# A change to a kernel

A Trainium2 kernel in Tile. Each change is traced through the code before it is run; then its result is given, and at the end why.

## The inputs

From the reference program:

~~~python
D_MODEL = 1024
BATCH = 1
SEQ = 512
DEPTH = 1
DEC_BATCH = 1
DEC_SEQ = 64
PAST_LEN = 128
CHUNK = 64
Q_BLOCK = 128
EPS = 1e-6
NEG = -1e30
D_MLSTM = D_MODEL
H_M = 4
DH_M = D_MLSTM // H_M
CONV_W = 4
H_A = 8
NOPE = 128
ROPE = 64
V_DIM = 128
Q_LORA = 384
KV_LORA = 256
D_ATT = H_A * V_DIM
ROPE_THETA = 10000.0
ATT_SCALE = (NOPE + ROPE) ** -0.5
SPLITS = (D_MLSTM, D_MLSTM, H_M, H_M, D_MLSTM, D_MLSTM, Q_LORA, KV_LORA, ROPE, D_ATT, D_MODEL, D_MODEL)
N_IN = D_MLSTM * 4 + H_M * 2 + Q_LORA + KV_LORA + ROPE + D_ATT + D_MODEL * 2
kernel_name = "mlstm_mla_gated_hybrid_stream_step"
_drawn_inputs = setup_inputs
def setup_inputs(seed: int = 0) -> dict:
    key = jax.random.key(seed)
    ks = jax.random.split(key, 32)
    f32 = jnp.float32
    def nrm(k, shape, scale):
        return jax.random.normal(k, shape, f32) * scale
    def gain(k, shape):
        return 1.0 + 0.02 * jax.random.normal(k, shape, f32)
    b_i = nrm(ks[0], (DEPTH, H_M), 0.1)
    b_f = jnp.linspace(3.0, 6.0, H_M, dtype=f32)[None, :] + nrm(ks[1], (DEPTH, H_M), 0.1)
    return {
        "x_prompt": nrm(ks[2], (BATCH, SEQ, D_MODEL), 1.0),
        "x_sample": nrm(ks[3], (DEC_BATCH, DEC_SEQ, D_MODEL), 1.0),
        "cache_ckv": nrm(ks[4], (DEPTH, DEC_BATCH, PAST_LEN, KV_LORA), 1.0),
        "cache_kr": nrm(ks[5], (DEPTH, DEC_BATCH, PAST_LEN, ROPE), 1.0),
        "state_conv": nrm(ks[6], (DEPTH, DEC_BATCH, CONV_W - 1, D_MLSTM), 1.0),
        "state_C": nrm(ks[7], (DEPTH, DEC_BATCH, H_M, DH_M, DH_M), 0.5),
        "state_n": nrm(ks[8], (DEPTH, DEC_BATCH, H_M, DH_M), 0.5),
        "state_m": nrm(ks[9], (DEPTH, DEC_BATCH, H_M), 1.0),
        "norm_g": gain(ks[10], (DEPTH, D_MODEL)),
        "w_in": nrm(ks[11], (DEPTH, D_MODEL, N_IN), D_MODEL ** -0.5),
        "b_if": jnp.concatenate([b_i, b_f], axis=-1),
        "conv_w": nrm(ks[12], (DEPTH, CONV_W, D_MLSTM), CONV_W ** -0.5),
        "conv_b": nrm(ks[13], (DEPTH, D_MLSTM), 0.02),
        "wq_m": nrm(ks[14], (DEPTH, H_M, DH_M, DH_M), DH_M ** -0.5),
        "wk_m": nrm(ks[15], (DEPTH, H_M, DH_M, DH_M), DH_M ** -0.5),
        "hnorm_g": gain(ks[16], (DEPTH, H_M, DH_M)),
        "qn_g": gain(ks[17], (DEPTH, Q_LORA)),
        "w_uq": nrm(ks[18], (DEPTH, Q_LORA, H_A * (NOPE + ROPE)), Q_LORA ** -0.5),
        "kvn_g": gain(ks[19], (DEPTH, KV_LORA)),
        "w_ukv": nrm(ks[20], (DEPTH, KV_LORA, H_A * (NOPE + V_DIM)), KV_LORA ** -0.5),
        "g_qn": gain(ks[21], (DEPTH, NOPE)),
        "g_qr": gain(ks[22], (DEPTH, ROPE)),
        "g_kn": gain(ks[23], (DEPTH, NOPE)),
        "g_kr": gain(ks[24], (DEPTH, ROPE)),
        "w_pm": nrm(ks[25], (DEPTH, D_MLSTM, D_MODEL), D_MLSTM ** -0.5),
        "w_pa": nrm(ks[26], (DEPTH, D_ATT, D_MODEL), D_ATT ** -0.5),
        "w_out": nrm(ks[27], (DEPTH, D_MODEL, D_MODEL), D_MODEL ** -0.5),
    }
def setup_inputs(seed=0):
    import zlib
    import numpy as np
    out = dict(_drawn_inputs(seed))
    spreads = {}
    factors = {'cache_kr': 3.616,
     'hnorm_g': 8.0,
     'qn_g': 8.0,
     'kvn_g': 2.88,
     'g_qn': 8.0,
     'g_qr': 8.0,
     'g_kn': 8.0}
    for name, (base, spread) in spreads.items():
        noise = np.random.default_rng([zlib.crc32(name.encode()), seed]).standard_normal(out[name].shape)
        drawn = base * np.exp(spread * noise) if base else spread * noise
        out[name] = __import__('jax').numpy.asarray(drawn.astype(out[name].dtype))
    for name, factor in factors.items():
        out[name] = (out[name] * factor).astype(out[name].dtype)
    return out
~~~

## The kernel

This version passes the check below. Parts that the changes do not touch are left out, as marked.

~~~python
from contextlib import ExitStack
import concourse.bass as bass
from concourse import mybir
from concourse._compat import with_exitstack
F32 = mybir.dt.float32
F32R = mybir.dt.float32r
BF16 = mybir.dt.bfloat16
AF = mybir.ActivationFunctionType
ALU = mybir.AluOpType
AX = mybir.AxisListType
P = 128
D = 1024
SEQ, DEC, PAST = 512, 64, 128
T = SEQ + DEC
TK = SEQ + PAST + DEC
TP = SEQ + P
H_M, DH = 4, 256
H_A, NOPE, ROPE, VD = 8, 128, 64, 128
QL, KL = 384, 256
QH = NOPE + ROPE
KB = D // P
EPS = 1e-6
NEG = -1e30
SCALE = float(QH) ** -0.5
HT = T // 2
START = "X0 A Q X1 C0 X2 B C1 S X3 X4 T0 L T1 T3 C3 C2 C4 T2 R T4 J"
PLAN = "G0 K0 Z0 H0 Z1 K1 H1 G2 G1 Z2 P0 H2 Z3 Z4 H3 G3 K2 P1 H4 G4 Z5 Z6 H5 G5 K3 Z7 P2 H6 H7 G6 G7 P3"
O_X, O_V, O_I, O_O, O_Z = 0, 1024, 2048, 2056, 3080
O_CQ, O_KV, O_ZA, O_GM, O_GA = 4104, 4488, 4808, 5832, 6856
TILES = [(0, 128), (128, 128), (256, 128), (384, 128), (512, 64)]
KTILES = [(0, 128), (128, 128), (256, 128), (384, 128), (512, 128), (640, 64)]
@with_exitstack
def layer(ctx: ExitStack, tc, A, O):
    nc = tc.nc
    act, dve, pool, pe, sp = nc.scalar, nc.vector, nc.gpsimd, nc.tensor, nc.sync
    PSUM = bass.MemoryType.PSUM
    def mkpool(es, name, bufs=1, **kw):
        return es.enter_context(tc.tile_pool(name=name, bufs=bufs, reuse_waits="tile", **kw))
# ... lines 39 to 47 left out
    def MM():
        return [pmm.tile([P, 512], F32, tag="mm", name="mm")[:, 0:HT] for _ in range(2)]
    def SA():
        return psa.tile([P, 512], F32, tag="sa", name="sa")
    def SK():
        return psk.tile([P, 512], F32, tag="sk", name="sk")
    HALVES = (slice(0, HT), slice(HT, T))
    ident = const.tile([P, P], F32, name="ident")
    sp.dma_start(ident, A["ident"])
    mhalf = const.tile([P, 8], F32, name="mhalf")
    dve.memset(mhalf, -0.5)
    def rsqrt_of(dst, ms, n):
        pool.tensor_tensor(dst, ms, mhalf[0:n, 0:dst.shape[-1]], op=ALU.pow)
    cols = const.tile([P, 82], F32, name="cols")
    gqn_c = const.tile([P, 1], F32, name="gqn_c")
    gkn_c = cols[:, 81:82]
    def load_cols(wp):
        rows = wp.tile([82, P], F32, name="rows")
        sp.dma_start(rows[0:24], A["state_conv"].rearrange("j (b p) -> (j b) p", p=P))
        sp.dma_start(rows[24:32], A["hnorm_g"].rearrange("h (e p) -> (h e) p", p=P))
        sp.dma_start(rows[32:64], A["conv_w"].rearrange("j (b p) -> (j b) p", p=P))
        sp.dma_start(rows[64:72], A["conv_b"].rearrange("o (b p) -> (o b) p", p=P))
        sp.dma_start(rows[72:80], A["state_n"].rearrange("h (e p) -> (h e) p", p=P))
        sp.dma_start(rows[80:81], A["g_qn"])
        sp.dma_start(rows[81:82], A["g_kn"])
        cps = SK()
        pe.transpose(cps[:, 0:82], rows, ident[0:82, 0:82])
        dve.tensor_copy(cols, cps[:, 0:82])
        dve.tensor_scalar(gqn_c, cols[:, 80:81], SCALE, None, ALU.mult)
    hhi = hpool.tile([P, KB, T], F32R, name="hhi")
    hlo = hpool.tile([P, KB, T], F32R, name="hlo")
    def split_of(hi, lo, src, eng=None):
        act.copy(hi, src)
        (eng or dve).tensor_tensor(lo, src, hi.bitcast(F32), op=ALU.subtract)
    def wload(srcs, nk, n, wp=None, unit=1024):
        wp = wp or wts
        shp = lambda t: t[:, 0:nk * n].rearrange("p (k c) -> p k c", k=nk)
        raw = shp(wts.tile([P, 6 * QH], F32, tag="raw", name="raw", bufs=2))
        o = 0
        for s in srcs:
            sp.dma_start(raw[:, o:o + s.shape[0] // P], s.rearrange("(k p) c -> p k c", p=P))
            o += s.shape[0] // P
        hi = shp(wp.tile([P, unit], F32R, tag="whi", name="whi", bufs=2))
        lo = shp(wp.tile([P, unit], F32R, tag="wlo", name="wlo", bufs=2))
        split_of(hi, lo, raw)
        return hi, lo
    def gemm_f(ps, w, x, nk, c0=0, k0=0):
        whi, wlo = w
        xhi, xlo = x
        trip = [(a, b, k) for a, b in ((whi, xhi), (whi, xlo), (wlo, xhi)) for k in range(nk)]
        for j, sl in enumerate(HALVES):
            for n, (a, b, k) in enumerate(trip):
                pe.matmul(ps[j], a[:, k0 + k, c0:c0 + P], b[:, k, sl], start=(n == 0), stop=(n == len(trip) - 1))
    def both(hs, ks):
        for i, x in enumerate((hhi, hlo)):
            pool.tensor_copy(hs[:, ks, i * DEC:(i + 1) * DEC], x[:, ks, SEQ:T].bitcast(F32))
    def gemm_s(out, ws, x, t0):
        trip = [(a[:, k], k0 + k) for k0, w in ws for a in w for k in range(a.shape[1])]
        for i, (a, k) in enumerate(trip):
            pe.matmul(out, x[:, k, t0:t0 + P], a, start=(i == 0), stop=(i == len(trip) - 1))
    def gemm_t(out, w, x, nk, t0, L, c0, n):
        whi, wlo = w
        xhi, xlo = x
        trip = [(a, b, k) for a, b in ((whi, xhi), (whi, xlo), (wlo, xhi)) for k in range(nk)]
        for i, (a, b, k) in enumerate(trip):
            pe.matmul(out, b[:, k, t0:t0 + L], a[:, k, c0:c0 + n],
                      start=(i == 0), stop=(i == len(trip) - 1))
    def fold(dst, ps):
        dve.tensor_copy(dst, ps[DEC:P])
        dve.tensor_tensor(dst, dst, ps[0:DEC], op=ALU.add)
    def fblock(wd, col, x):
        w = wload([wd[:, col:col + P]], KB, P)
        ps = MM()
        gemm_f(ps, w, x, KB)
        return ps
    hx = (hhi, hlo)
    acol = gp.tile([P, 5, 4], F32, name="acol")
    wst = gp.tile([P, 5, 4], F32, name="wst")
    emc = gp.tile([P, 5, 4], F32, name="emc")
    decB = gp.tile([P, 5, 4], F32, name="decB")
    gT = gp.tile([P, 2, 5, 4], F32, name="gT")
    dve.memset(gT[64:P, 0, 4], NEG)
    dve.memset(gT[64:P, 1, 4], 100.0)
    gscr = drm.tile([2, 20, P], F32, name="gscr")
    gmscr = drm.tile([KB, P, T], F32, name="gmscr")
    part = pp.tile([P, KB, T], F32, name="part")
    def gm_block(f, tg):
        z = fblock(A["w_in"], O_GM + f * P, hx)
        for j, sl in enumerate(HALVES):
            act.activation(tg[:, sl], z[j], AF.Tanh, scale=0.5)
        sp.dma_start(gmscr[f], tg)
    mla_es = ctx.enter_context(ExitStack())
    mp = mkpool(mla_es, "mla", side="right")
    cqhi = mp.tile([P, 3, T + DEC], F32R, name="cqhi")
    cqlo = mp.tile([P, 3, SEQ], F32R, name="cqlo")
    ckhi = mp.tile([P, 2, TK + DEC], F32R, name="ckhi")
    cklo = mp.tile([P, 2, TK - DEC], F32R, name="cklo")
    krhi = mp.tile([P, TK], F32R, name="krhi")
    krlo = mp.tile([P, TK], F32R, name="krlo")
    cgq = mp.tile([P, 5, ROPE], F32, name="cgq")
    sgq = mp.tile([P, 5, ROPE], F32, name="sgq")
    with ExitStack() as es:
        s0 = mkpool(es, "start0", side="right")
        s1 = mkpool(es, "start", side="right")
        sw = mkpool(es, "startw", side="right")
        s2 = mkpool(es, "start2", side="right")
        nB = s0.tile([P, D], F32, tag="nB", name="nB", bufs=1)
        ones = s0.tile([P, P], F32, name="ones")
        dve.memset(ones, 1.0)
        small = {}
        for name, n in (("qn_g", QL), ("kvn_g", KL), ("g_kr", ROPE), ("g_qr", ROPE), ("b_if", 8)):
            small[name] = s0.tile([P, n], F32, name=name + "_b")
        wrm = s2.tile([P, P], BF16, name="wrm")
        dve.memset(wrm, 0.0)
        wps = SK()
        for _ in range(60):
            pe.matmul(wps[:, 0:P], wrm, wrm, start=True, stop=True)
        cos2 = s2.tile([P, 5, ROPE], F32, name="cos2")
        sin2 = s2.tile([P, 5, ROPE], F32, name="sin2")
        cgk = s2.tile([P, 5, ROPE], F32, name="cgk")
        sgk = s2.tile([P, 5, ROPE], F32, name="sgk")
        gq = s2.tile([P, ROPE], F32, name="gq")
        def load_small():
            for name in list(small)[1:]:
                sp.dma_start(small[name], A[name].rearrange("o d -> (o d)").partition_broadcast(P))
            for tb, src in ((cos2, A["cos2"]), (sin2, A["sin2"])):
                sp.dma_start(tb, src)
            pool.tensor_scalar(gq, small["g_qr"], SCALE, None, ALU.mult)
            for cg, sg, g in ((cgk, sgk, small["g_kr"]), (cgq, sgq, gq)):
                pool.tensor_tensor(cg, cos2, g.unsqueeze(1).broadcast_to([P, 5, ROPE]), op=ALU.mult)
                for a, b in ((0, 32), (32, 0)):
                    pool.tensor_tensor(sg[:, :, a:a + 32], sin2[:, :, a:a + 32],
                                       g[:, b:b + 32].unsqueeze(1).broadcast_to([P, 5, 32]), op=ALU.mult)
        NKV = KL + ROPE
        wB = [sw.tile([P, KB, NKV + 8], F32R, name=f"wB{i}") for i in range(2)]
        wA = [sw.tile([P, KB, QL], F32R, name=f"wA{i}") for i in range(2)]
        hs = s2.tile([P, KB, P], F32R, name="hs")
        rif = s2.tile([P, KB, 8], F32, name="rif")
        def load_a():
            for k0 in range(0, KB, 2):
                raw = (part.rearrange("p f t -> p (f t)")[:, k0 * QL:(k0 + 2) * QL].rearrange("p (k c) -> p k c", k=2) if k0 < 6
                       else s1.tile([P, 2, QL], F32, tag="rawA", name="rawA", bufs=2))
                sp.dma_start(raw, A["w_in"][k0 * P:(k0 + 2) * P, O_CQ:O_CQ + QL].rearrange("(k p) c -> p k c", p=P))
                split_of(wA[0][:, k0:k0 + 2], wA[1][:, k0:k0 + 2], raw)
        def load_b():
            sp.dma_start(rif, A["w_in"][:, O_I:O_I + 8].rearrange("(k p) c -> p k c", p=P))
            split_of(wB[0][:, :, NKV:], wB[1][:, :, NKV:], rif)
            for k0 in range(0, KB, 2):
                raw = s1.tile([P, 2, QL], F32, tag="rawA", name="rawA", bufs=2)
                rv = raw[:, :, 0:NKV]
                sp.dma_start(rv, A["w_in"][k0 * P:(k0 + 2) * P, O_KV:O_KV + NKV].rearrange("(k p) c -> p k c", p=P))
                split_of(wB[0][:, k0:k0 + 2, 0:NKV], wB[1][:, k0:k0 + 2, 0:NKV], rv)
        def rope_t(dst, xr, cg, sg, n, L, eng):
            t = s2.tile([P, ROPE], F32, tag="rt", name="rt", bufs=2)
            eng.tensor_tensor(t[0:L, 0:32], xr[0:L, 32:64], sg[0:L, n, 0:32], op=ALU.mult)
            eng.tensor_tensor(t[0:L, 32:64], xr[0:L, 0:32], sg[0:L, n, 32:64], op=ALU.mult)
            eng.tensor_tensor(dst, xr[0:L], cg[0:L, n], op=ALU.mult)
            eng.tensor_tensor(dst, dst, t[0:L], op=ALU.add)
        def x_tile(n):
            t0, L = TILES[n]
            xt = s1.tile([P, D], F32, tag="xt", name="xt", bufs=3)
            sp.dma_start(xt[0:L], A["x_prompt"][t0:t0 + L] if n < 4 else A["x_sample"])
            if n == 0:
                sp.dma_start(nB, A["norm_g"].rearrange("o d -> (o d)").partition_broadcast(P))
            st = s1.tile([P, 8], F32, tag="st", name="st", bufs=3)
            xs = s1.tile([P, D], F32, tag="xs", name="xs", bufs=1)
            act.activation(xs[0:L], xt[0:L], AF.Square, scale=D ** -0.5, accum_out=st[0:L, 0:1])
            dve.tensor_scalar(st[0:L, 1:2], st[0:L, 0:1], EPS, None, ALU.add)
            rsqrt_of(st[0:L, 2:3], st[0:L, 1:2], L)
            dve.scalar_tensor_tensor(xs[0:L], xt[0:L], st[0:L, 2:3], nB[0:L], ALU.mult, ALU.mult)
            for q in range(2):
                ps = SA()
                for k in range(4):
                    kk = 4 * q + k
                    pe.transpose(ps[:, k * P:(k + 1) * P], xs[:, kk * P:(kk + 1) * P], ident)
                pv = ps.rearrange("p (k t) -> p k t", k=4)[:, :, 0:L]
                qk = slice(4 * q, 4 * q + 4)
# ... lines 225 to 227 left out
        def cq_tile(n):
            t0, L = TILES[n]
            ps = SK()
            cq = ps[0:L, 0:QL]
            cqn = s2.tile([P, QL], F32, tag="cqn", name="cqn", bufs=2)
            if n < 4:
                gemm_t(cq, wA, hx, KB, t0, L, 0, QL)
            else:
                gemm_s(ps[:, 0:QL], [(0, wA)], hs, 0)
                cq = cqn[0:L]
                fold(cq, ps[:, 0:QL])
            sq = s2.tile([P, QL], F32, tag="sq", name="sq", bufs=1)
            s4 = s2.tile([P, 2], F32, tag="s4", name="s4", bufs=2)
            act.activation(sq[0:L], cq, AF.Square, scale=QL ** -0.5, accum_out=s4[0:L, 0:1])
            dve.tensor_scalar(s4[0:L, 1:2], s4[0:L, 0:1], EPS, None, ALU.add)
            rsqrt_of(s4[0:L, 1:2], s4[0:L, 1:2], L)
            dve.scalar_tensor_tensor(cqn[0:L], cq, s4[0:L, 1:2], small["qn_g"][0:L], ALU.mult, ALU.mult)
            ps = SA()
            for k in range(3):
                pe.transpose(ps[:, k * P:(k + 1) * P], cqn[:, k * P:(k + 1) * P], ident)
            pv = ps.rearrange("p (k t) -> p k t", k=4)[:, 0:3, 0:L]
            split_of(cqhi[:, :, t0:t0 + L], cqlo[:, :, t0:t0 + L] if n < 4 else cqhi[:, :, T:], pv)
        def ck_tile(n):
            t0, L = TILES[n]
            ps = SK()
            if n < 4:
                gemm_t(ps[0:L, 0:NKV + 8], wB, hx, KB, t0, L, 0, NKV + 8)
            else:
                gemm_s(ps[:, 0:NKV + 8], [(0, wB)], hs, 0)
                pn = s2.tile([P, QL], F32, tag="cqn", name="cqn", bufs=2)
                fold(pn[0:L, 0:NKV + 8], ps[:, 0:NKV + 8])
                ps = pn
            ck, kr = ps[0:L, 0:KL], ps[0:L, KL:NKV]
            sq = s2.tile([P, QL], F32, tag="sq", name="sq", bufs=1)
            s4 = s2.tile([P, 4], F32, tag="s5", name="s5", bufs=2)
            act.activation(sq[0:L, 0:KL], ck, AF.Square, scale=KL ** -0.5, accum_out=s4[0:L, 0:1])
            act.activation(sq[0:L, 0:ROPE], kr, AF.Square, scale=ROPE ** -0.5, accum_out=s4[0:L, 1:2])
            dve.tensor_scalar(s4[0:L, 2:4], s4[0:L, 0:2], EPS, None, ALU.add)
            rsqrt_of(s4[0:L, 2:4], s4[0:L, 2:4], L)
            ckn = s2.tile([P, KL], F32, tag="ckn", name="ckn", bufs=2)
            dve.scalar_tensor_tensor(ckn[0:L], ck, s4[0:L, 2:3], small["kvn_g"][0:L], ALU.mult, ALU.mult)
            krn = s2.tile([P, ROPE], F32, tag="krn", name="krn", bufs=2)
            dve.tensor_scalar(krn[0:L], kr, s4[0:L, 3:4], None, ALU.mult)
            dve.tensor_tensor(gT[0:L, :, n], ps[0:L, NKV:NKV + 8].rearrange("p (a b) -> p a b", a=2),
                              small["b_if"][0:L].rearrange("p (a b) -> p a b", a=2), op=ALU.add)
            kro = s2.tile([P, 2, ROPE], F32, tag="kro", name="kro", bufs=2)
            rope_t(kro[0:L, 0], krn, cgk, sgk, n, L, pool)
# ... lines 275 to 282 left out
        def latent(ckn, kro, kt0, L):
            ps = SA()
            for k in range(2):
                pe.transpose(ps[:, k * P:(k + 1) * P], ckn[:, k * P:(k + 1) * P], ident)
            pe.transpose(ps[:, 2 * P:3 * P], kro.rearrange("p a b -> p (a b)"), ident)
            pv = ps.rearrange("p (k t) -> p k t", k=4)[:, 0:2, 0:L]
            split_of(ckhi[:, :, kt0:kt0 + L], cklo[:, :, kt0:kt0 + L] if L == P else ckhi[:, :, TK:], pv)
            split_of(krhi[:, kt0:kt0 + L], krlo[:, kt0:kt0 + L], ps[:, 2 * P:2 * P + L])
        def gates():
            gw = s0.tile([P, D], F32, tag="nB", name="gwork", bufs=1)
            g = gw[:, 7 * P:7 * P + 120].rearrange("p (a b) -> p a b", a=6)
            def gt(i):
                return g[:, i].rearrange("p (t h) -> p t h", t=5)
# ... lines 296 to 312 left out
            for q in range(2):
                pe.transpose(ps[0:20, q * P:(q + 1) * P], gT[:, q].rearrange("p t h -> p (t h)"), ident)
            dve.tensor_copy(gr[:, 2:4], ps[0:20, 0:2 * P].rearrange("p (a b) -> p a b", a=2))
            dve.tensor_tensor_scan(bb, ones[0:20], nM, 0.0, ALU.mult, ALU.add)
            dve.tensor_tensor(aa, lm, bb, op=ALU.subtract)
            dve.tensor_tensor_scan(lm, aa, aa, -3.0e38, ALU.max, ALU.max)
            ps = SA()
            pe.transpose(ps[0:1, 0:20], bb[:, P - 1:P], ident[0:20, 0:20])
            pe.transpose(ps[0:1, 32:52], lm[:, P - 1:P], ident[0:20, 0:20])
            rw = gp.tile([1, 6, 20], F32, name="mrows")
            bl, ml, m0, mx, mo, de = (rw[:, i] for i in range(6))
            dve.tensor_copy(bl, ps[0:1, 0:20])
            dve.tensor_copy(ml, ps[0:1, 32:52])
            dve.memset(m0[:, 0:4], 0.0)
            sp.dma_start(m0[:, 16:20], A["state_m"])
            for c in range(5):
                s = slice(4 * c, 4 * c + 4)
# ... lines 330 to 336 left out
            ps = SA()
            pe.matmul(ps[:, 0:20], ones[0:1], de, start=True, stop=True)
            pe.transpose(ps[0:20, 32:33], m0, ident[0:1, 0:1])
            pe.transpose(ps[0:20, 34:35], mx, ident[0:1, 0:1])
            mc = gw[0:20, 7 * P + 120:7 * P + 122]
            act.activation(decB.rearrange("p t h -> p (t h)"), ps[:, 0:20], AF.Exp)
# ... lines 343 to 350 left out
            for q, srow in enumerate((aa, ast, nm)):
                pe.transpose(ps[:, 20 * q:20 * q + 20], srow, ident[0:20, 0:20])
            pv = ps[:, 0:60].rearrange("p (q t h) -> p q t h", q=3, t=5)
            dve.tensor_copy(acol, pv[:, 0])
            act.activation(wst, pv[:, 1], AF.Exp)
            act.activation(emc, pv[:, 2], AF.Exp)
        def past():
            pk = s2.tile([P, KL], F32, tag="ckn", name="ckn", bufs=2)
            sp.dma_start(pk, A["cache_ckv"])
            pr = s2.tile([P, 2, ROPE], F32, tag="kro", name="kro", bufs=2)
            for a in range(2):
                sp.dma_start(pr[:, a], A["cache_kr"])
            latent(pk, pr, SEQ, PAST)
        def load_q():
            sp.dma_start(small["qn_g"], A["qn_g"].rearrange("o d -> (o d)").partition_broadcast(P))
        steps = {"Q": load_q, "X": x_tile, "A": load_a, "S": load_small, "B": load_b, "L": lambda: load_cols(s2), "C": cq_tile,
                 "T": ck_tile, "R": past, "J": gates,
                 "G": lambda f: gm_block(f, s1.tile([P, D], F32, tag="xt", name="tg", bufs=3)[:, 0:T])}
        for tok in START.split():
            steps[tok[0]](*(int(a) for a in tok[1:]))
    with ExitStack() as es:
        hap = mkpool(es, "ha", side="right")
# ... lines 373 to 376 left out
        def q_tile(wq, n, qT, qrT):
            t0, L = TILES[n]
            ps = SK()
            qs = ap.tile([P, 2, QH], F32, tag="qs", name="qs", bufs=2)
            pv = ps[:, 0:2 * QH].rearrange("p (h c) -> p h c", h=2)
# ... lines 382 to 387 left out
            r4 = ap.tile([P, 4], F32, tag="r4", name="r4", bufs=3)
            sq = ap.tile([P, NOPE], F32, tag="sq", name="sq", bufs=1)
            for hh in range(2):
                act.activation(sq[0:L], qs[0:L, hh, 0:NOPE], AF.Square, scale=NOPE ** -0.5, accum_out=r4[0:L, hh:hh + 1])
                act.activation(sq[0:L, 0:ROPE], qs[0:L, hh, NOPE:], AF.Square, scale=ROPE ** -0.5, accum_out=r4[0:L, 2 + hh:3 + hh])
            dve.tensor_scalar(r4[0:L], r4[0:L], EPS, None, ALU.add)
            rsqrt_of(r4[0:L], r4[0:L], L)
            qr = ap.tile([P, 2, ROPE], F32, tag="qr", name="qr", bufs=1)
# ... lines 396 to 399 left out
            t = ap.tile([P, 2, ROPE], F32, tag="rt", name="rt", bufs=1)
            for a, b in ((0, 32), (32, 0)):
                pool.tensor_tensor(t[0:L, :, a:a + 32], xr[0:L, :, b:b + 32],
                                   sgq[0:L, n, a:a + 32].unsqueeze(1).broadcast_to([L, 2, 32]), op=ALU.mult)
            pool.tensor_tensor(qr[0:L], xr[0:L], cgq[0:L, n].unsqueeze(1).broadcast_to([L, 2, ROPE]), op=ALU.mult)
            pool.tensor_tensor(qr[0:L], qr[0:L], t[0:L], op=ALU.add)
            q2 = ap.tile([P, 2, 2, ROPE], F32R, tag="q2", name="q2", bufs=1)
            dve.tensor_copy(q2[0:L, :, 0], qr[0:L])
            dve.tensor_tensor(q2[0:L, :, 1], qr[0:L], q2[0:L, :, 0].bitcast(F32), op=ALU.subtract)
            yield
            ps2 = SK()
            for hh in range(2):
                pe.transpose(ps2[:, hh * P:(hh + 1) * P], qs[:, hh, 0:NOPE], ident)
                pe.transpose(ps2[:, (2 + hh) * P:(3 + hh) * P], q2[:, hh].rearrange("p s c -> p (s c)").bitcast(F32), ident)
            for hh in range(2):
                act.activation(qT[hh][:, t0:t0 + L], ps2[:, hh * P:hh * P + L], AF.Copy, scale=gqn_c)
            dve.tensor_copy(qrT[:, :, t0:t0 + L], ps2.rearrange("p (k t) -> p k t", k=4)[:, 2:4, 0:L])
            yield
        def k_tile(wk, n, kT, v):
            t0, L = KTILES[n]
            ps = SK()
            pv = ps.rearrange("p (h c) -> p h c", h=2)
            kn = ap.tile([P, 2, NOPE], F32, tag="kn", name="kn", bufs=2)
# ... lines 423 to 430 left out
            r2 = ap.tile([P, 2], F32, tag="r2", name="r2", bufs=3)
            sq = ap.tile([P, NOPE], F32, tag="sq", name="sq", bufs=1)
# ... lines 433 to 438 left out
            yield
            ps2 = SK()
            for hh in range(2):
                pe.transpose(ps2[:, hh * P:(hh + 1) * P], kn[:, hh], ident)
            for hh in range(2):
                act.activation(kT[hh][:, t0:t0 + L], ps2[:, hh * P:hh * P + L], AF.Copy, scale=gkn_c)
            yield
        pt5 = aq.tile([P, 2 * P], F32, name="pt5")
        pool.memset(pt5[:, PAST + DEC:2 * P], 0.0)
        def soft(ps, L, n, pt=None):
            pt = aq.tile([P, n], F32, tag=f"P{n}", name=f"P{n}", bufs=1) if pt is None else pt
            sc = ap.tile([P, 4], F32, tag="sc", name="sc", bufs=4)
            dve.tensor_reduce(sc[0:L, 0:1], ps, AX.X, ALU.max, negate=True)
            act.activation(pt[0:L, 0:n], ps, AF.Exp, bias=sc[0:L, 0:1], accum_out=sc[0:L, 1:2])
            dve.reciprocal(sc[0:L, 2:3], sc[0:L, 1:2])
            dve.tensor_scalar(pt[0:L, 0:n], pt[0:L, 0:n], sc[0:L, 2:3], 0.5, ALU.mult, ALU.mult)
            return pt
        def z_block(h):
            z = fblock(A["w_in"], O_ZA + h * P, hx)
            za = aq.tile([P, T], F32, tag="za", name="za", bufs=2)
            for j, sl in enumerate(HALVES):
                act.activation(za[:, sl], z[j], AF.Tanh, scale=0.5)
                dve.scalar_tensor_tensor(za[:, sl], za[:, sl], 1.0, z[j], ALU.add, ALU.mult)
            return za
        def head(hh, qT, qrT, kT, v, za, ha):
            pts = []
            for i in range(4):
                n, q0 = P * (i + 1), P * i
                ps = SA()
                pe.matmul(ps[:, 0:n], qT[hh][:, q0:q0 + P], kT[hh][:, 0:n], start=True, stop=False)
                for kr in (krhi, krlo):
                    pe.matmul(ps[:, 0:n], qrT[:, hh, q0:q0 + P], kr[:, 0:n], start=False, stop=(kr is krlo))
# ... lines 471 to 473 left out
            nk = PAST + DEC
            pe.matmul(ps[:, 0:nk], qT[hh][:, SEQ:TP], kT[hh][:, SEQ:TK], start=True, stop=False)
            for kr in (krhi, krlo):
                pe.matmul(ps[:, 0:nk], qrT[:, hh, SEQ:TP], kr[:, SEQ:TK], start=False, stop=(kr is krlo))
            soft(ps[:, 0:nk], P, nk, pt5[:, 0:nk])
            pT = aq.tile([P, 10 * P], F32, tag="pT", name="pT", bufs=1)
            off = []
            o = 0
            for j in range(4):
                w = (4 - j) * P
                ps = SA()
                for i in range(j, 4):
                    pe.transpose(ps[:, (i - j) * P:(i - j + 1) * P], pts[i][:, j * P:(j + 1) * P], ident)
                (act.copy if j % 2 else dve.tensor_copy)(pT[:, o:o + w], ps[:, 0:w])
                off.append(o)
                o += w
            ps = SA()
            for j in range(2):
                pe.transpose(ps[:, j * P:(j + 1) * P], pt5[:, j * P:(j + 1) * P], ident)
            pTs = aq.tile([P, 2, DEC], F32, tag="pTs", name="pTs", bufs=1)
            act.copy(pTs, ps.rearrange("p (k t) -> p k t", k=4)[:, 0:2, 0:DEC])
# ... lines 495 to 498 left out
            dve.tensor_tensor(za[:, 0:SEQ], of, za[:, 0:SEQ], op=ALU.mult)
            pe.matmul(ps[:, 256:256 + DEC], v[:, 4, hh], pTs[:, 0], start=True, stop=False)
            pe.matmul(ps[:, 256:256 + DEC], v[:, 5, hh], pTs[:, 1], start=False, stop=True)
            dve.tensor_tensor(za[:, SEQ:T], ps[:, 256:256 + DEC], za[:, SEQ:T], op=ALU.mult)
            split_of(ha[0][:, hh], ha[1][:, hh], za)
        def kq(p):
            qT = [aq.tile([P, TP], F32, tag="qT", name="qT", bufs=4) for _ in range(2)]
            qrT = aq.tile([P, 2, TP], F32R, tag="qrT", name="qrT", bufs=2)
# ... lines 507 to 509 left out
            kT = [ak.tile([P, TK], F32, tag="kT", name="kT", bufs=4) for _ in range(2)]
            v = ak.tile([P, 6, 2, VD], F32, tag="v", name="v", bufs=2)
            pool.memset(v[DEC:P, 5], 0.0)
            wk = wload([A["w_ukv"][:, 512 * p:512 * (p + 1)]], 2, 512, cw, 6 * QH)
            wq = wload([A["w_uq"][:, 2 * QH * p:2 * QH * (p + 1)]], 3, 2 * QH, cw, 6 * QH)
            run = []
            for g in [k_tile(wk, n, kT, v) for n in range(6)] + [q_tile(wq, n, qT, qrT) for n in range(5)]:
# ... lines 517 to 523 left out
        def proj_a(p, ha):
            for c in range(2):
                w = wload([A["w_pa"][2 * P * p:2 * P * (p + 1), 512 * c:512 * (c + 1)]], 2, 512)
                for e in range(4):
                    f = 4 * c + e
                    ps = MM()
                    gemm_f(ps, w, ha, 2, c0=e * P)
                    for j, sl in enumerate(HALVES):
                        if p == 0:
                            act.copy(part[:, f, sl], ps[j])
                        else:
                            dve.tensor_tensor(part[:, f, sl], part[:, f, sl], ps[j], op=ALU.add)
        tens, zas, has = {}, {}, {}
        for tok in PLAN.split():
# ... lines 538 to 540 left out
            elif kind == "G":
                gm_block(i, aq.tile([P, T], F32, tag="tg", name="tg", bufs=1))
            elif kind == "Z":
                zas[i] = z_block(i)
            elif kind == "H":
                if i % 2 == 0:
                    has[i // 2] = [hap.tile([P, 2, T], F32R, tag=f"ha{k}", name=f"ha{k}", bufs=1) for k in range(2)]
# ... lines 548 to 551 left out
    def ga_block(f, wp):
        tg = wp.tile([P, T], F32, tag="tg", name="tg", bufs=1)
        z = fblock(A["w_in"], O_GA + f * P, hx)
        for j, sl in enumerate(HALVES):
            act.activation(tg[:, sl], z[j], AF.Tanh, scale=0.5)
        dve.scalar_tensor_tensor(part[:, f], tg, 1.0, part[:, f], ALU.add, ALU.mult)
    NP = 3 + T + 3
    DV = DH + 2
    with ExitStack() as es:
        lp = mkpool(es, "mlstm", side="right")
        hmp = mkpool(es, "hm", side="right")
        hmhi = hmp.tile([P, KB, T], F32R, name="hmhi")
        hmlo = hmp.tile([P, KB, T], F32R, name="hmlo")
        mask = lp.tile([P, P], F32, name="mask")
        pool.memset(mask, 0.0)
        pool.affine_select(mask, mask, pattern=[[1, P]], compare_op=ALU.is_ge, fill=NEG, base=0, channel_multiplier=-1)
        stash = lp.tile([P, 2, 3, KB], F32, name="stash")
        nstash = lp.tile([P, 2, H_M, 2], F32, name="nstash")
# ... lines 570 to 572 left out
        def conv_block(b, uhi, ulo, e):
            ps = fblock(A["w_in"], O_X + b * P, hx)
            xp = lp.tile([P, NP], F32, tag="xp", name="xp", bufs=1)
# ... lines 576 to 582 left out
            W = NP - 3
            acc = lp.tile([P, W], F32, tag="acc", name="acc", bufs=2)
# ... lines 585 to 587 left out
            th = lp.tile([P, W], F32, tag="th", name="th", bufs=1)
# ... lines 589 to 592 left out
        def v_block(b, va, e):
            ps = fblock(A["w_in"], O_V + b * P, hx)
            vf = lp.tile([P, TP], F32, tag="vf", name="vf", bufs=1)
# ... lines 596 to 606 left out
        def gate_block(b, gate, e):
            ps = fblock(A["w_in"], O_O + b * P, hx)
            to = lp.tile([P, T], F32, tag="to", name="to", bufs=1)
            for j, sl in enumerate(HALVES):
                act.activation(to[:, sl], ps[j], AF.Tanh, scale=0.5)
            ps = fblock(A["w_in"], O_Z + b * P, hx)
            tz = lp.tile([P, T], F32, tag="tz", name="tz", bufs=1)
            for j, sl in enumerate(HALVES):
                act.activation(tz[:, sl], ps[j], AF.Tanh, scale=0.5)
                dve.scalar_tensor_tensor(tz[:, sl], tz[:, sl], 1.0, ps[j], ALU.add, ALU.mult)
            dve.scalar_tensor_tensor(gate[:, e], to, 1.0, tz, ALU.add, ALU.mult)
        def mhead(h):
            uhi = lp.tile([P, 2, T], F32R, tag="uhi", name="uhi", bufs=1)
            ulo = lp.tile([P, 2, T], F32R, tag="ulo", name="ulo", bufs=1)
            for e in range(2):
                conv_block(2 * h + e, uhi, ulo, e)
            gate = lp.tile([P, 2, T], F32, tag="gate", name="gate", bufs=2)
            for e in range(2):
                gate_block(2 * h + e, gate, e)
            hgB = lp.tile([P, DH], F32, tag="hgB", name="hgB", bufs=2)
            sp.dma_start(hgB, A["hnorm_g"][h].partition_broadcast(P))
            pool.tensor_scalar(hgB, hgB, 0.25, None, ALU.mult)
            va = [lp.tile([P, 5, DV], F32R, tag=f"va{i}", name=f"va{i}", bufs=1) for i in range(2)]
# ... lines 630 to 632 left out
            for e in range(2):
                v_block(2 * h + e, va, e)
            w = wload([A["wq_m"][h], A["wk_m"][h]], 4, DH)
            qf = lp.tile([P, 2, TP], F32, tag="qf", name="qf", bufs=1)
            kf = lp.tile([P, 2, TP], F32, tag="kf", name="kf", bufs=1)
            pool.memset(qf[:, :, T:TP], 0.0)
            pool.memset(kf[:, :, T:TP], 0.0)
            for dst, k0, s in ((qf, 0, 0.5), (kf, 2, 0.5 / 16.0)):
                for e in range(2):
                    ps = MM()
                    gemm_f(ps, w, (uhi, ulo), 2, c0=e * P, k0=k0)
                    for j, sl in enumerate(HALVES):
                        act.activation(dst[:, e, sl], ps[j], AF.Copy, scale=s)
            gs = gscr.rearrange("q (c h) t -> q h c t", h=H_M)
            E = lp.tile([P, 5, P], F32, tag="E", name="E", bufs=1)
            wi = lp.tile([P, 5, P], F32, tag="wi", name="wi", bufs=1)
            sp.dma_start(E, gs[0, h].partition_broadcast(P))
            sp.dma_start(wi, gs[1, h].partition_broadcast(P))
            for c in range(5):
                dve.scalar_tensor_tensor(E[:, c], E[:, c], acol[:, c, h:h + 1], mask, ALU.add, ALU.add)
            act.activation(E, E, AF.Exp)
            tm = lp.tile([P, 2, T], F32, tag="tm", name="tm", bufs=1)
            Chl = [lp.tile([P, 2, DV], F32R, tag=f"C{i}", name=f"C{i}", bufs=1) for i in range(2)]
            C = {}
            def three(out, a, b, first, last):
                for i, (x, y) in enumerate(((a[0], b[0]), (a[0], b[1]), (a[1], b[0]))):
                    pe.matmul(out, x, y, start=(first and i == 0), stop=(last and i == 2))
            for c in (4, 0, 1, 2, 3):
# ... lines 661 to 663 left out
                if c in (0, 4):
                    C[s] = lp.tile([P, 2, DV], F32, tag="Cf", name="Cf", bufs=2)
# ... lines 666 to 670 left out
                if inter:
                    split_of(Chl[0], Chl[1], Cc)
                ps = SK()
                for e in range(2):
                    pe.matmul(ps[0:L, 0:L], kf[:, e, t0:t0 + L], qf[:, e, t0:t0 + L], start=(e == 0), stop=(e == 1))
                SE = lp.tile([P, P], F32, tag="SE", name="SE", bufs=2)
                dve.tensor_tensor(SE[0:L, 0:L], ps[0:L, 0:L], E[0:L, c, 0:L], op=ALU.mult)
                SEs = [lp.tile([P, P], F32R, tag=f"SE{i}", name=f"SE{i}", bufs=2) for i in range(2)]
                split_of(SEs[0][0:L, 0:L], SEs[1][0:L, 0:L], SE[0:L, 0:L])
                if inter:
                    qi = lp.tile([P, 2, P], F32, tag="qi", name="qi", bufs=1)
                    pool.tensor_tensor(qi[:, :, 0:L], qf[:, :, t0:t0 + L],
                                       wi[:, c, 0:L].unsqueeze(1).broadcast_to([P, 2, L]), op=ALU.mult)
                    qis = [lp.tile([P, 2, P], F32R, tag=f"qi{i}", name=f"qi{i}", bufs=1) for i in range(2)]
                    split_of(qis[0][:, :, 0:L], qis[1][:, :, 0:L], qi[:, :, 0:L], pool)
                ps = SK()
                for e in range(2):
                    pe.transpose(ps[0:L, e * P:(e + 1) * P], kf[:, e, t0:t0 + L], ident)
                kw = [lp.tile([P, DH], F32R, tag=f"kw{i}", name=f"kw{i}", bufs=2 - i) for i in range(2)]
                ws = wst[0:L, c, h:h + 1]
                act.activation(kw[0][0:L], ps[0:L, 0:DH], AF.Copy, scale=ws)
                dve.scalar_tensor_tensor(kw[1][0:L], ps[0:L, 0:DH], ws, kw[0][0:L].bitcast(F32), ALU.mult, ALU.subtract)
                nd = SA()
                three(nd[0:L, 0:DV], [x[0:L, 0:L] for x in SEs], [x[0:L, c] for x in va], True, not inter)
                if inter:
                    for e in range(2):
                        three(nd[0:L, 0:DV], [x[:, e, 0:L] for x in qis], [x[:, e] for x in Chl], False, e == 1)
                for e in range(2):
                    dc = SK()
                    three(dc[:, 0:DV], [x[0:L, e * P:(e + 1) * P] for x in kw], [x[0:L, c] for x in va], True, True)
                    if inter:
                        dve.scalar_tensor_tensor(Cc[:, e], Cc[:, e], decB[:, c, h:h + 1], dc[:, 0:DV], ALU.mult, ALU.add)
                    else:
                        dve.tensor_copy(Cc[:, e], dc[:, 0:DV])
                sc = lp.tile([P, 8], F32, tag="sc", name="sc", bufs=3)
                hn = lp.tile([P, DH], F32, tag="hn", name="hn", bufs=2)
# ... lines 707 to 715 left out
                for e in range(2):
                    pe.transpose(ps[:, e * P:e * P + L], hn[0:L, e * P:(e + 1) * P], ident[0:L, 0:L])
                n = TILES[c][1]
                dve.tensor_tensor(tm[:, :, t0:t0 + n], ps.rearrange("p (k t) -> p k t", k=4)[:, 0:2, 0:n],
                                  gate[:, :, t0:t0 + n], op=ALU.mult)
            for s, dst in ((0, Cp), (1, Cs)):
                sp.dma_start(dst[h], C[s][:, :, 0:DH])
                dve.tensor_copy(nstash[:, s, h], C[s][:, :, DH])
            split_of(hmhi[:, 2 * h:2 * h + 2], hmlo[:, 2 * h:2 * h + 2], tm)
# ... lines 725 to 728 left out
        for f in range(1, KB):
            ga_block(f, lp)
        ps = SK()
        pe.transpose(ps[0:48, 0:P], stash.rearrange("p s j b -> p (s j b)"), ident)
        pe.transpose(ps[0:16, P:2 * P], nstash.rearrange("p s h e -> p (s h e)"), ident)
        orow = lp.tile([48, P], F32, name="orow")
        nrow = lp.tile([16, P], F32, name="nrow")
# ... lines 736 to 740 left out
        hs = lp.tile([P, 2 * T], F32R, tag="uhi", name="hs", bufs=1)[:, 0:KB * P].rearrange("p (k t) -> p k t", k=KB)
        for f in range(KB):
            tg = lp.tile([P, NP if f % 3 == 0 else NP - 3], F32, tag=("xp", "th", "acc")[f % 3], name="tgm", bufs=2 if f % 3 == 2 else 1)[:, 0:T]
            sp.dma_start(tg, gmscr[f])
            ps = fblock(A["w_pm"], f * P, (hmhi, hmlo))
            mt = lp.tile([P, 5, P], F32, tag="E" if f % 2 else "wi", name="mt", bufs=1).rearrange("p a b -> p (a b)")[:, 0:T]
# ... lines 747 to 751 left out
        NB = 256
        for nb in range(D // NB):
            cs = slice(nb * NB, (nb + 1) * NB)
            w = [wload([A["w_out"][0:512, cs]], 4, NB)]
            raw = lp.tile([P, 4, NB], F32, tag="gate", name="wraw", bufs=2)
            sp.dma_start(raw, A["w_out"][512:D, cs].rearrange("(k p) c -> p k c", p=P))
            hi = lp.tile([P, 4, NB], F32R, tag=("qf", "kf")[nb % 2], name="whi2", bufs=1)
            lo = lp.tile([P, 4, NB], F32R, tag=("tm", "ulo")[nb % 2], name="wlo2", bufs=1)
            split_of(hi, lo, raw)
            w.append((hi, lo))
            for n, (t0, L) in enumerate(TILES):
                xt = lp.tile([P, NB], F32, tag="kw0", name="xr", bufs=2)
                src = A["x_prompt"][t0:t0 + L] if n < 4 else A["x_sample"]
                dst = O["y_p"][t0:t0 + L] if n < 4 else O["y_s"]
                sp.dma_start(xt[0:L], src[:, cs])
                ps = SK() if n % 2 else SA()
                y = lp.tile([P, NB], F32, tag="hn", name="y", bufs=2)
                if n == 4:
# ... lines 770 to 773 left out
                    for q, (x, u, i, k) in enumerate(trip):
                        pe.matmul(ps[0:L, 0:NB], x[:, 4 * u + k, t0:t0 + L], w[u][i][:, k], start=(q == 0), stop=(q == len(trip) - 1))
                dve.scalar_tensor_tensor(y[0:L], ps[0:L, 0:NB], 0.5, xt[0:L], ALU.mult, ALU.add)
                sp.dma_start(dst[:, cs], y[0:L])
_IN = {
    "x_prompt": (512, 1024), "x_sample": (64, 1024), "cache_ckv": (128, 256), "cache_kr": (128, 64),
    "state_conv": (3, 1024), "state_C": (1024, 256), "state_n": (4, 256), "state_m": (1, 4),
    "norm_g": (1, 1024), "w_in": (1024, 7880), "b_if": (1, 8), "conv_w": (4, 1024), "conv_b": (1, 1024),
    "wq_m": (4, 256, 256), "wk_m": (4, 256, 256), "hnorm_g": (4, 256), "qn_g": (1, 384), "w_uq": (384, 1536),
    "kvn_g": (1, 256), "w_ukv": (256, 2048), "g_qn": (1, 128), "g_qr": (1, 64), "g_kn": (1, 128), "g_kr": (1, 64),
    "w_pm": (1024, 1024), "w_pa": (1024, 1024), "w_out": (1024, 1024),
}
_OUT = [
    ("y_p", (512, 1024), (1, 512, 1024)), ("y_s", (64, 1024), (1, 64, 1024)),
    ("ckv_p", (512, 256), (1, 1, 512, 256)), ("kr_p", (512, 64), (1, 1, 512, 64)),
    ("conv_p", (3, 1024), (1, 1, 3, 1024)), ("C_p", (1024, 256), (1, 1, 4, 256, 256)),
# ... lines 790 to 794 left out
def kernel(**inputs):
    import numpy as np
    import concourse.bacc as _bacc
    import concourse.tile as _tile
    from concourse.bass_utils import run_bass_kernel_spmd as _run
    nc = _bacc.Bacc("TRN2", target_bir_lowering=False, num_devices=1, dynamic_dma_scratch_size=1024)
    arrays, A, O = {}, {}, {}
    def add(name, a):
        arrays["in_" + name] = a
        A[name] = nc.dram_tensor("in_" + name, a.shape, F32, kind="ExternalInput").ap()
    for name, shape in _IN.items():
        add(name, np.ascontiguousarray(inputs[name]).reshape(shape))
    half = ROPE // 2
    inv = np.power(np.float32(10000.0), -np.arange(half, dtype=np.float32) / np.float32(half)).astype(np.float32)
    pos = np.concatenate([np.arange(SEQ), PAST + np.arange(P)]).astype(np.float32)
    ang = pos[:, None] * inv[None, :]
    cos, sin = np.cos(ang).astype(np.float32), np.sin(ang).astype(np.float32)
    lay = lambda a: np.ascontiguousarray(a.reshape(5, P, ROPE).transpose(1, 0, 2))
    add("cos2", lay(np.concatenate([cos, cos], axis=1)))
    add("sin2", lay(np.concatenate([-sin, sin], axis=1)))
    add("ident", np.eye(P, dtype=np.float32))
    for name, shape, _ in _OUT:
        O[name] = nc.dram_tensor("out_" + name, shape, F32, kind="ExternalOutput").ap()
    with _tile.TileContext(nc, schedule_with_timeline_sim=True) as tc:
        layer(tc, A, O)
    r = _run(nc, [arrays], core_ids=[0])
    return tuple(r.results[0]["out_" + name].reshape(full) for name, _, full in _OUT)
~~~

## The check

Each version is built for the chip and then run in the instruction-level simulator with its race detector on. The run must end, and the outputs must be finite and agree with the reference within bounds. A version can fail by a data race, a semaphore race, a deadlock, NaN or inf, wrong values, a read of memory that it has not written, or a refusal by the build. The simulator fills memory that was never written with NaN and refuses most reads of bytes that still belong to an earlier tile. Tile gives a tile its slot at its first write; tiles of one tag take their slots in the order in which the code first writes them, while other ready work may be reordered; a deadlock over slots is found when the kernel is built.

## Change 1, to the kernel above

~~~diff
--- before.py
+++ after.py
@@ -19,11 +19,12 @@
 QL, KL = 384, 256
 QH = NOPE + ROPE
 KB = D // P
+NVEC = D + QL + KL + 2 * ROPE + 8
 EPS = 1e-6
 NEG = -1e30
 SCALE = float(QH) ** -0.5
 HT = T // 2
-START = "X0 A Q X1 C0 X2 B C1 S X3 X4 T0 L T1 T3 C3 C2 C4 T2 R T4 J"
+START = "X0 V A X1 C0 X2 B C1 S X3 X4 T0 L T1 T3 C3 C2 C4 T2 T4 R J"
 PLAN = "G0 K0 Z0 H0 Z1 K1 H1 G2 G1 Z2 P0 H2 Z3 Z4 H3 G3 K2 P1 H4 G4 Z5 Z6 H5 G5 K3 Z7 P2 H6 H7 G6 G7 P3"
 O_X, O_V, O_I, O_O, O_Z = 0, 1024, 2048, 2056, 3080
 O_CQ, O_KV, O_ZA, O_GM, O_GA = 4104, 4488, 4808, 5832, 6856
@@ -53,7 +54,6 @@
         return psk.tile([P, 512], F32, tag="sk", name="sk")
     HALVES = (slice(0, HT), slice(HT, T))
     ident = const.tile([P, P], F32, name="ident")
-    sp.dma_start(ident, A["ident"])
     mhalf = const.tile([P, 8], F32, name="mhalf")
     dve.memset(mhalf, -0.5)
     def rsqrt_of(dst, ms, n):
@@ -63,13 +63,7 @@
     gkn_c = cols[:, 81:82]
     def load_cols(wp):
         rows = wp.tile([82, P], F32, name="rows")
-        sp.dma_start(rows[0:24], A["state_conv"].rearrange("j (b p) -> (j b) p", p=P))
-        sp.dma_start(rows[24:32], A["hnorm_g"].rearrange("h (e p) -> (h e) p", p=P))
-        sp.dma_start(rows[32:64], A["conv_w"].rearrange("j (b p) -> (j b) p", p=P))
-        sp.dma_start(rows[64:72], A["conv_b"].rearrange("o (b p) -> (o b) p", p=P))
-        sp.dma_start(rows[72:80], A["state_n"].rearrange("h (e p) -> (h e) p", p=P))
-        sp.dma_start(rows[80:81], A["g_qn"])
-        sp.dma_start(rows[81:82], A["g_kn"])
+        sp.dma_start(rows, A["rows"])
         cps = SK()
         pe.transpose(cps[:, 0:82], rows, ident[0:82, 0:82])
         dve.tensor_copy(cols, cps[:, 0:82])
@@ -154,24 +148,32 @@
         nB = s0.tile([P, D], F32, tag="nB", name="nB", bufs=1)
         ones = s0.tile([P, P], F32, name="ones")
         dve.memset(ones, 1.0)
-        small = {}
+        smallB = s0.tile([P, NVEC - D], F32, name="smallB")
+        small, o = {}, 0
         for name, n in (("qn_g", QL), ("kvn_g", KL), ("g_kr", ROPE), ("g_qr", ROPE), ("b_if", 8)):
-            small[name] = s0.tile([P, n], F32, name=name + "_b")
+            small[name] = smallB[:, o:o + n]
+            o += n
+        vec = s2.tile([1, NVEC], F32, name="vec")
+        def load_vec():
+            sp.dma_start(vec, A["vec"])
+            sp.dma_start(ident, A["ident"])
+            for o, n, dst in ((0, 512, nB[:, 0:512]), (512, 512, nB[:, 512:D]), (D, 512, smallB[:, 0:512]),
+                              (D + 512, NVEC - D - 512, smallB[:, 512:])):
+                ps = SK()
+                pe.matmul(ps[:, 0:n], ones[0:1], vec[:, o:o + n], start=True, stop=True)
+                dve.tensor_copy(dst, ps[:, 0:n])
         wrm = s2.tile([P, P], BF16, name="wrm")
         dve.memset(wrm, 0.0)
         wps = SK()
-        for _ in range(60):
+        for _ in range(24):
             pe.matmul(wps[:, 0:P], wrm, wrm, start=True, stop=True)
-        cos2 = s2.tile([P, 5, ROPE], F32, name="cos2")
-        sin2 = s2.tile([P, 5, ROPE], F32, name="sin2")
+        cs2 = s2.tile([P, 2, 5, ROPE], F32, name="cs2")
+        cos2, sin2 = cs2[:, 0], cs2[:, 1]
         cgk = s2.tile([P, 5, ROPE], F32, name="cgk")
         sgk = s2.tile([P, 5, ROPE], F32, name="sgk")
         gq = s2.tile([P, ROPE], F32, name="gq")
         def load_small():
-            for name in list(small)[1:]:
-                sp.dma_start(small[name], A[name].rearrange("o d -> (o d)").partition_broadcast(P))
-            for tb, src in ((cos2, A["cos2"]), (sin2, A["sin2"])):
-                sp.dma_start(tb, src)
+            sp.dma_start(cs2, A["cs2"])
             pool.tensor_scalar(gq, small["g_qr"], SCALE, None, ALU.mult)
             for cg, sg, g in ((cgk, sgk, small["g_kr"]), (cgq, sgq, gq)):
                 pool.tensor_tensor(cg, cos2, g.unsqueeze(1).broadcast_to([P, 5, ROPE]), op=ALU.mult)
@@ -207,8 +209,6 @@
             t0, L = TILES[n]
             xt = s1.tile([P, D], F32, tag="xt", name="xt", bufs=3)
             sp.dma_start(xt[0:L], A["x_prompt"][t0:t0 + L] if n < 4 else A["x_sample"])
-            if n == 0:
-                sp.dma_start(nB, A["norm_g"].rearrange("o d -> (o d)").partition_broadcast(P))
             st = s1.tile([P, 8], F32, tag="st", name="st", bufs=3)
             xs = s1.tile([P, D], F32, tag="xs", name="xs", bufs=1)
             act.activation(xs[0:L], xt[0:L], AF.Square, scale=D ** -0.5, accum_out=st[0:L, 0:1])
@@ -361,9 +361,7 @@
             for a in range(2):
                 sp.dma_start(pr[:, a], A["cache_kr"])
             latent(pk, pr, SEQ, PAST)
-        def load_q():
-            sp.dma_start(small["qn_g"], A["qn_g"].rearrange("o d -> (o d)").partition_broadcast(P))
-        steps = {"Q": load_q, "X": x_tile, "A": load_a, "S": load_small, "B": load_b, "L": lambda: load_cols(s2), "C": cq_tile,
+        steps = {"V": load_vec, "X": x_tile, "A": load_a, "S": load_small, "B": load_b, "L": lambda: load_cols(s2), "C": cq_tile,
                  "T": ck_tile, "R": past, "J": gates,
                  "G": lambda f: gm_block(f, s1.tile([P, D], F32, tag="xt", name="tg", bufs=3)[:, 0:T])}
         for tok in START.split():
@@ -777,10 +775,10 @@
                 sp.dma_start(dst[:, cs], y[0:L])
 _IN = {
     "x_prompt": (512, 1024), "x_sample": (64, 1024), "cache_ckv": (128, 256), "cache_kr": (128, 64),
-    "state_conv": (3, 1024), "state_C": (1024, 256), "state_n": (4, 256), "state_m": (1, 4),
-    "norm_g": (1, 1024), "w_in": (1024, 7880), "b_if": (1, 8), "conv_w": (4, 1024), "conv_b": (1, 1024),
-    "wq_m": (4, 256, 256), "wk_m": (4, 256, 256), "hnorm_g": (4, 256), "qn_g": (1, 384), "w_uq": (384, 1536),
-    "kvn_g": (1, 256), "w_ukv": (256, 2048), "g_qn": (1, 128), "g_qr": (1, 64), "g_kn": (1, 128), "g_kr": (1, 64),
+    "state_C": (1024, 256), "state_m": (1, 4),
+    "w_in": (1024, 7880),
+    "wq_m": (4, 256, 256), "wk_m": (4, 256, 256), "hnorm_g": (4, 256), "w_uq": (384, 1536),
+    "w_ukv": (256, 2048),
     "w_pm": (1024, 1024), "w_pa": (1024, 1024), "w_out": (1024, 1024),
 }
 _OUT = [
@@ -810,8 +808,10 @@
     ang = pos[:, None] * inv[None, :]
     cos, sin = np.cos(ang).astype(np.float32), np.sin(ang).astype(np.float32)
     lay = lambda a: np.ascontiguousarray(a.reshape(5, P, ROPE).transpose(1, 0, 2))
-    add("cos2", lay(np.concatenate([cos, cos], axis=1)))
-    add("sin2", lay(np.concatenate([-sin, sin], axis=1)))
+    add("cs2", np.stack([lay(np.concatenate([cos, cos], axis=1)), lay(np.concatenate([-sin, sin], axis=1))], axis=1))
+    given = lambda names: [np.asarray(inputs[name]) for name in names]
+    add("rows", np.concatenate([a.reshape(-1, P) for a in given(("state_conv", "hnorm_g", "conv_w", "conv_b", "state_n", "g_qn", "g_kn"))]))
+    add("vec", np.concatenate([a.reshape(1, -1) for a in given(("norm_g", "qn_g", "kvn_g", "g_kr", "g_qr", "b_if"))], axis=1))
     add("ident", np.eye(P, dtype=np.float32))
     for name, shape, _ in _OUT:
         O[name] = nc.dram_tensor("out_" + name, shape, F32, kind="ExternalOutput").ap()
~~~

### Trace

1. The diff in order.
- `NVEC = D + QL + KL + 2 * ROPE + 8` is new. `START` goes from `X0 A Q X1 ... T2 R T4 J` to `X0 V A X1 ... T2 T4 R J`.
- The DMA of `ident` leaves the top of `layer`.
- `load_cols` makes one DMA from `A["rows"]` in place of seven.
- The five `small` tiles become slices of `smallB`. A `[1, NVEC]` tile `vec` is added, and `load_vec` fills `vec`, `ident`, `nB` and `smallB`, using SK tiles and `ones`.
- Warm-up matmuls fall from 60 to 24. `cos2` and `sin2` become halves of `cs2`, loaded by one DMA.
- `x_tile` loses its `norm_g` DMA into `nB`. `load_q` goes, and step `V` arrives.
- `_IN` loses the small inputs; `rows`, `vec` and `cs2` are added on the host.

2. Sizes of the packed vector. `NVEC` = 1024 + 384 + 256 + 128 + 8 = 1800. `smallB` has 776 columns. The slices are 0:384 `qn_g`, 384:640 `kvn_g`, 640:704 `g_kr`, 704:768 `g_qr`, 768:776 `b_if`. The host concatenates `norm_g`, `qn_g`, `kvn_g`, `g_kr`, `g_qr`, `b_if`, in the same order after the first 1024. The names and offsets agree.

3. The broadcast in `load_vec`. The trips are (0,512), (512,512), (1024,512), (1536,264). The last has 1800 - 1024 - 512 = 264 columns, and `smallB[:, 512:]` has 776 - 512 = 264. Each uses one SK tile of 512 fp32, which is one bank of 2 KiB, as the Trainium skill's page on PSUM bounds a matmul output. Stationary `ones[0:1]` is [1, 128] and moving `vec[:, o:o+n]` is [1, n], both on partition 0, fp32 in SBUF. The contraction is one row, so each output partition gets a copy. `ones` is written by `dve.memset(ones, 1.0)` before any step runs. The copy on the vector engine reads one PSUM operand and writes SBUF. Legal, and the loop variable `o` is local to the function, so the outer `o` is not disturbed.

4. The rows. `state_conv` gives 3·1024/128 = 24 rows, `hnorm_g` 8, `conv_w` 32, `conv_b` 8, `state_n` 8, `g_qn` 1, `g_kn` 1: 82 in all, in the old order 0, 24, 32, 64, 72, 80, 81. This matches `rows = wp.tile([82, P], ...)`.

5. The tables. `lay` returns [128, 5, 64], and `np.stack(..., axis=1)` gives [128, 2, 5, 64], the shape of `cs2`. `cos2` is index 0 and `sin2` index 1. The consumers in `load_small` read them after the DMA in the same function. `S` follows `V` in `START`, so `g_qr` and `g_kr` are written by then.

6. Removed inputs. `hnorm_g` stays in `_IN`, and `mhead` reads `A["hnorm_g"][h]`. `state_m` stays for `gates`. No printed line reads `A["norm_g"]`, `A["g_qn"]` or the other removed names any more; parts of the code are left out, so nothing is claimed about those.

7. Who writes `nB` and `ident` before the first read? The driver is `for tok in START.split(): steps[tok[0]](*(int(a) for a in tok[1:]))`, so each step is traced at once, in string order. The first token is `X0`, the second `V`. For `X0`:
- `sp.dma_start(xt[0:L], A["x_prompt"]...)` writes `xt`.
- `act.activation(xs[0:L], xt[0:L], AF.Square, ...)` and the rsqrt use `st` and `mhalf`, both written.
- `dve.scalar_tensor_tensor(xs[0:L], xt[0:L], st[0:L, 2:3], nB[0:L], ...)` reads `nB`.

Before the change, the `if n == 0` DMA just above this line wrote `nB`. That DMA is gone. The only remaining writer is `dve.tensor_copy(dst, ps[:, 0:n])` in `load_vec`, traced at token `V`, after `X0`. No other printed line touches `nB` earlier; it is only allocated by `nB = s0.tile(...)`.

8. Can the framework move the write in front of the read? Dependencies are taken from the access history in the order of tracing. The read at `X0` comes first, so the later write is a write after a read and must follow it; nothing creates an edge from the later write to the earlier read. The scheduler may reorder ready work but not against that edge. The read therefore meets an `nB` that has no value, and indeed a tile that has no slot, since the slot comes with the first write.

9. The same question for `ident`. In `X0`, `pe.transpose(ps[:, k * P:(k + 1) * P], xs[:, kk * P:(kk + 1) * P], ident)` runs eight times. The DMA that filled `ident` stood beside its allocation and is now `sp.dma_start(ident, A["ident"])` inside `load_vec`. The warm-up matmuls use `wrm`, not `ident`. So `ident` too is read before its only write. Of x_tile, three lines are left out after the transposes; they follow both reads in program order and cannot supply the bytes in time.

10. Could `x_tile` defer its body, so that `V` precedes it? The driver drops the return value, so a generator would never have run in the passing version either; the body runs at the call. The fault stands.

11. The remaining places. `T2 T4 R` in place of `T2 R T4`: `past` writes `SEQ:SEQ+128` of `ckhi` and `krhi`, while the last tile's columns lie at 640 and beyond (`KTILES[5]`); those are disjoint, and `J` still follows both. Rows 64 to 127 of the rotating `ckn` and `kro` slots in `T4` depend on lines of `ck_tile` left out; no finding is drawn. `gwork` shares tag `nB` with one buffer and is first written in `J`, after every `x_tile`. `vec` adds 7200 bytes per partition to `s2`; the total of the region cannot be formed from the printed lines.

12. The weighing. Packing, offsets and shapes all hold. The order of the first two tokens does not: on every schedule `X0` reads `nB` (and next `ident`) before `V` writes them. The first to be met is the vector instruction's read of `nB`, a read of memory never written. A refusal or stuck build over a tile read without a slot is a lesser possibility, as is NaN being what is reported. The forecast is a read of unwritten memory.

Verdict before the run: it reads memory that it has not written, or goes out of bounds (chance of passing: 3 in 100).

### Result

The version read memory that it had not written, or went out of bounds.

~~~text
RuntimeError: Attempt to read data for sbuf tensor nB_121 (id: 26) accessed memory that's uninitialized
~~~

## Trying a fix

Steps 7 and 9 found this: nB_121 in the message is `nB`, which `X0` reads before `V` writes it. A repair must trace the write of `nB` before `x_tile(0)` reads it. Putting `V` first covers `ident` as well and keeps the packed load whole.

~~~diff
--- before.py
+++ after.py
@@ -25,5 +25,5 @@
 SCALE = float(QH) ** -0.5
 HT = T // 2
-START = "X0 V A X1 C0 X2 B C1 S X3 X4 T0 L T1 T3 C3 C2 C4 T2 T4 R J"
+START = "V X0 A X1 C0 X2 B C1 S X3 X4 T0 L T1 T3 C3 C2 C4 T2 T4 R J"
 PLAN = "G0 K0 Z0 H0 Z1 K1 H1 G2 G1 Z2 P0 H2 Z3 Z4 H3 G3 K2 P1 H4 G4 Z5 Z6 H5 G5 K3 Z7 P2 H6 H7 G6 G7 P3"
 O_X, O_V, O_I, O_O, O_Z = 0, 1024, 2048, 2056, 3080
~~~

With `V` first, `nB`, `smallB` and `ident` are all written before any traced read; `load_vec` itself needs only `vec` and `ones`. The failing run had reached the simulator, so the build had accepted the space and the removed inputs. What remains is the `T4 R` order: `T4` would take slots last filled by `T3`, whose rows 64 to 127 are likely finite. A later hidden fault is possible but looks small. Chance of passing: 90 in 100.

The patched version passed the check.

The run confirms that tracing `V` first clears the read of unwritten memory and that no second fault shows; the patched version was not run on a chip. The patch cures the fault and keeps every packed load. It gives up one order: the DMAs of `vec` and `ident` now stand before that of `xt` for `X0` in the order of tracing. The forecast's word on rows 64 to 127 in `T4` is a guess that rests partly on left-out lines of `ck_tile`.

## Why change 1 failed

The rule that decides the case is that a vector instruction's read, like most reads, needs a write traced before it. It comes from the code, the order of tracing and the message. That the reader is the `dve.scalar_tensor_tensor` of `x_tile(0)` is likely, since the message names only the tensor. Before the change, `nB` was protected by the DMA under `if n == 0:` in `x_tile`, and `ident` by its DMA at the top of `layer`.

A chip would be harmed: by the code, the first 128 prompt rows would be scaled with whatever bytes lay there, and transposed against an unloaded `ident`. No chip run was made.

The trace in hindsight. The forecast before the first run was right, and for the real cause. Steps 7 and 8 decided it.

One clause of step 8 speaks only of the build, not of the run: "a tile that has no slot". The message reports a read in an allocated SBUF tensor, so the tile had an address when it was read in the simulator. The same result settles the doubt in step 12: the build neither refused nor got stuck.

Step 9's second fault, `ident`, is real in the code, though the failing run stopped before showing it; the patched version lacks it, since `load_vec`, which also loads `ident`, is now traced before `X0`. The recounted 1800, 776, 264, 82 and 7200 hold. Step 11 drew no finding on `T2 T4 R` because of left-out lines; the patched version keeps that order and passed.

To carry over. When a load moves out of a function into its own step of an ordered plan, find the first reader of every buffer it fills, and check that the new step stands before that reader in tracing order.
